# A change to a kernel

A Trainium2 kernel in raw Bass for eight cores. Each change is traced through the code before it is run; then its result is given, and at the end why.

## The inputs

From the reference program:

~~~python
D_MODEL = 1024
BATCH = 8
SEQ = 8192
DEPTH = 1
HEAD_DIM = 64
N_Q_HEADS = 8
N_KV_HEADS = 2
GQA_GROUP = N_Q_HEADS // N_KV_HEADS
D_ATTN = N_Q_HEADS * HEAD_DIM
D_KV = N_KV_HEADS * HEAD_DIM
D_CONV = D_MODEL - D_ATTN
D_MIX = D_ATTN + D_CONV
D_IN = D_ATTN + 2 * D_KV + 3 * D_CONV
WINDOW = 128
BLOCK = 128
CONV_WIDTH = 3
D_FF = 2816
ROPE_THETA = 10000.0
EPS = 1e-6
N_MOD = 6
def setup_inputs(seed: int = 0) -> dict:
    key = jax.random.key(seed)
    ks = jax.random.split(key, 20)
    f32 = jnp.float32
    nrm = lambda k, shape, scale: (jax.random.normal(k, shape, f32) * scale)
    gain = lambda k, shape: 1.0 + 0.05 * jax.random.normal(k, shape, f32)
    L = DEPTH
    return {
        "x": jax.random.normal(ks[0], (BATCH, SEQ, D_MODEL), f32),
        "c": jax.random.normal(ks[1], (BATCH, D_MODEL), f32),
        "positions": jnp.arange(SEQ, dtype=jnp.int32)[None, :]
                     + jax.random.randint(ks[2], (BATCH, 1), 0, 4096, dtype=jnp.int32),
        "ada_w": nrm(ks[3], (L, D_MODEL, N_MOD * D_MODEL), 0.5 * D_MODEL ** -0.5),
        "ada_b": nrm(ks[4], (L, N_MOD * D_MODEL), 0.02),
        "norm1_g": gain(ks[5], (L, D_MODEL)),
        "w_in": nrm(ks[6], (L, D_MODEL, D_IN), D_MODEL ** -0.5),
        "b_in": nrm(ks[7], (L, D_IN), 0.02),
        "conv_w": nrm(ks[8], (L, CONV_WIDTH, D_CONV), CONV_WIDTH ** -0.5),
        "attn_sinks": nrm(ks[9], (L, N_Q_HEADS), 0.5),
        "out_norm_attn_g": gain(ks[10], (L, D_ATTN)),
        "out_norm_conv_g": gain(ks[11], (L, D_CONV)),
        "w_o": nrm(ks[12], (L, D_MIX, D_MODEL), D_MIX ** -0.5),
        "norm2_g": gain(ks[13], (L, D_MODEL)),
        "w_up": nrm(ks[14], (L, D_MODEL, 2 * D_FF), D_MODEL ** -0.5),
        "ffn_conv_w": nrm(ks[15], (L, CONV_WIDTH, D_FF), CONV_WIDTH ** -0.5),
        "ffn_conv_b": nrm(ks[16], (L, D_FF), 0.02),
        "w_down": nrm(ks[17], (L, D_FF, D_MODEL), D_FF ** -0.5),
        "final_norm_g": gain(ks[18], (D_MODEL,)),
    }
~~~

## The kernel

This version passes the check below. Parts that the changes do not touch are left out, as marked.

~~~python
import math
from contextlib import ExitStack
import numpy as np
import concourse.bass as bass
import concourse.mybir as mybir
from concourse.bass_utils import run_bass_kernel_spmd
F32 = mybir.dt.float32
BF16 = mybir.dt.bfloat16
I32 = mybir.dt.int32
AF = mybir.ActivationFunctionType
ALU = mybir.AluOpType
D = 1024
DFF = 2816
NJ = DFF // 128
T = 512
EPS = 1e-6
C1 = 6.28125
C2 = 2 * math.pi - 6.28125
NWI = 2
NWU = 3
NWD = 8
A_KIND = ["q", "q", "q", "q", "k"] + ["xs", "gb", "gc"] * 4
DELTA = 0.10
MSPAN = 0.84
def staged(n, names, cost):
    for t in range(n + len(names) - 1):
        for s in range(len(names) - 1, -1, -1):
            if 0 <= t - s < n:
                yield names[s], t - s
        yield None, cost
def mixer_order(c):
# ... lines 32 to 38 left out
    yield None, 2.0
    yield "rstd1", 0
    yield None, 2.0
    yield from staged(4, ["xn1", "tr1", "ev1"], 2.5)
    yield from staged(21, ["win", "win_ev"], 2.2)
    yield from staged(5, ["rope_mm", "rope_ev"], 1.8)
    yield "css", 0
# ... lines 46 to 51 left out
    yield None, 2.0
    yield "rstd2", 0
    yield None, 2.0
    yield from staged(4, ["xn2", "tr2", "ev2"], 2.5)
def ffn_order(c):
    yield from staged(NJ, ["up", "conv", "gate"], 4.3)
    for ph in range(2):
        for j in range(NJ):
            yield "dn", ph * NJ + j
            yield None, 1.1
        for tt in range(4):
            yield "dn_ev", ph * 4 + tt
            if tt % 2 == 1:
                yield None, 1.0
    yield "sq3", 0
    yield None, 1.0
    yield "rstd3", 0
    yield None, 1.0
    for hf in range(2):
        yield "fin", hf
        yield None, 1.0
def schedule(NCH):
# ... lines 74 to 76 left out
    TF = sum(i for n, i in ffn_order(0) if n is None)
    TM = sum(i for n, i in mixer_order(0) if n is None)
# ... lines 79 to 101 left out
def score_tiles(c, qb):
    kbs = (["prev"] if c * 4 + qb > 0 else []) + ["cur"]
    return [(g, kb) for g in range(2) for kb in kbs]
def psum_uses(order):
    count = [0] * 8
    uses = {}
    def use(key, bank):
        uses[key] = (bank, count[bank])
        count[bank] += 1
# ... lines 111 to 115 left out
    for n, c, i in order:
# ... lines 117 to 130 left out
        elif n in ("atr", "wo"):
            use((n, c, i), 5 + i % 2)
        elif n == "tr2":
            use((n, c, i), [4, 7, 5, 6][i])
        elif n == "up":
            use(("gate", c, i), 2 * (i % 2))
            use(("val", c, i), 2 * (i % 2) + 1)
        elif n == "dn" and i % NJ == 0:
            for tt in range(4):
                use(("dn", c, (i // NJ) * 4 + tt), tt)
    return uses
def build_nc(S):
    NCH = S // T
    nc = bass.Bass("TRN2", target_bir_lowering=False)
    order = schedule(NCH)
    uses = psum_uses(order)
    def din(name, shape, dt=F32):
        return nc.dram_tensor(name, shape, dt, kind="ExternalInput").ap()
    x_d = din("x", [S, D])
# ... lines 150 to 172 left out
    out_d = nc.dram_tensor("out", [S, D], F32, kind="ExternalOutput").ap()
    ws_bf = nc.dram_tensor("ws_bf", [9 + NJ, 128, 8 * 256], BF16, kind="Internal").ap()
    wdn_bf = nc.dram_tensor("wdn_bf", [DFF, D], BF16, kind="Internal").ap()
    with ExitStack() as stack:
        def sb(name, shape, dt=F32):
            return stack.enter_context(nc.sbuf_tensor("sb_" + name, shape, dt))
        def sem(name):
            return stack.enter_context(nc.semaphore(name))
        ps = [stack.enter_context(nc.psum_tensor(f"ps{i}", [128, 512], F32)) for i in range(8)]
        psb = [p[:].bitcast(BF16) for p in ps]
        xin = [sb(f"xin{i}", [128, 4, D]) for i in range(2)]
        xn = [sb(f"xn{i}", [128, D], BF16) for i in range(2)]
        hTm = sb("hTm", [128, 8, T], BF16)
        hTf = sb("hTf", [128, 8, T], BF16)
        wsi = [sb(f"wsi{i}", [128, 8, 256], BF16) for i in range(NWI)]
        wsu = [sb(f"wsu{i}", [128, 8, 256], BF16) for i in range(NWU)]
        wdn = [sb(f"wdn{i}", [128, 512], BF16) for i in range(NWD)]
# ... lines 190 to 196 left out
        t1 = sb("t1", [128, T])
        t2 = sb("t2", [128, T])
        Vaug = [sb(f"Vaug{s}", [128, 4, 2, 65], BF16) for s in range(2)]
        maskb = [sb(f"maskb{i}", [128, T], BF16) for i in range(2)]
        pT = [sb(f"pT{i}", [128, T], BF16) for i in range(8)]
        yat = sb("yat", [128, 512])
        ynb = [sb(f"ynb{i}", [128, 512], BF16) for i in range(2)]
        xs_sb = [sb(f"xs_sb{i}", [128, T]) for i in range(2)]
        ub = [sb(f"ub{i}", [128, T + 2]) for i in range(2)]
        ucar = sb("ucar", [128, 4, 2])
        cbuf = [sb(f"cbuf{i}", [128, T]) for i in range(2)]
        ysq = [sb(f"ysq{i}", [128, T], BF16) for i in range(4)]
        ang, kf, rr, absr = xs_sb[0], xs_sb[1], cbuf[0], cbuf[1]
        yT = sb("yT", [128, 8, T], BF16)
        a1b = [sb(f"a1b{i}", [128, T]) for i in range(2)]
        fT = sb("fT", [128, NJ, T], BF16)
        gcar = sb("gcar", [128, NJ, 2])
        stt_ = sb("stt_", [128, 24])
        rs_v = sb("rs_v", [128, 24])
        rs_y = sb("rs_y", [128, 24])
        expo = sb("expo", [128, 8])
# ... lines 218 to 244 left out
        gcat = sb("gcat", [128, 8])
        fcw = sb("fcw", [128, NJ * 3])
        fcb = sb("fcb", [128, NJ])
        gfin_b = sb("gfin_b", [128, D])
        cst_f = a1b[0]
        ident_b = sb("ident_b", [128, 128], BF16)
        rperm_b = sb("rperm_b", [128, 128], BF16)
# ... lines 252 to 256 left out
        ps_full = [sem(f"ps{b}_full") for b in range(8)]
        ps_free = [sem(f"ps{b}_free") for b in range(8)]
# ... lines 259 to 263 left out
        d_wds = [sem(f"d_wdown_in{i}") for i in range(2)]
        d_wdo = [sem(f"d_wdown_out{i}") for i in range(2)]
        d_x = [[sem(f"d_x{i}{h}") for h in range(2)] for i in range(2)]
        d_out = [[sem(f"d_out{i}{h}") for h in range(2)] for i in range(2)]
        d_pos = sem("d_pos")
        d_wi = [sem(f"d_wsi{i}") for i in range(NWI)]
        d_wu = [sem(f"d_wsu{i}") for i in range(NWU)]
        d_wd = [sem(f"d_wdn{i}") for i in range(NWD)]
# ... lines 272 to 282 left out
        s_xn = sem("dve_xn")
        s_c0 = sem("act_conv0")
        s_ysq = sem("act_ysq")
        s_qk = sem("dve_qk")
        s_ynb = sem("dve_ynb")
        s_a1 = sem("act_a1")
        s_silu = sem("act_silu")
        s_wd = sem("pe_wdn")
        s_fin = sem("dve_fin")
        s_rstd = [sem(f"pool_rstd{w}") for w in range(3)]
        s_rsa = sem("pool_rstd_attn")
        v_seq = sem("dve_seq")
# ... lines 295 to 297 left out
        def freed(key):
            b, n = uses[key]
            return ps_free[b], n + 1
        def filled(key):
            b, n = uses[key]
            return ps_full[b], n + 1
        block = stack.enter_context(nc.Block())
        @block.tensor
        def _(e):
            def start_use(key):
                b, n = uses[key]
                if n > 0:
                    e.wait_ge(ps_free[b], n)
                return ps[b], psb[b], ps_full[b]
            e.wait_ge(s_const, 2)
            colv = {0: 0, 1: 1, 3: 2, 4: 3}
            for v in range(6):
                s = v % 2
                e.wait_ge(d_ada[s], 16 * (v // 2 + 1))
                if v in colv:
                    for oc in range(8):
                        col = colv[v] * 8 + oc
                        for kc in range(8):
                            ins = e.matmul(ps[0][:, col:col + 1], lhsT=adasb[s][:, kc, oc * 128:(oc + 1) * 128],
                                           rhs=ca_bf[:, kc:kc + 1], start=kc == 0, stop=kc == 7)
                    ins.then_inc(s_adaread if v < 4 else ps_full[0], 1)
                else:
                    for h in range(2):
                        p, _, full = start_use(("g", 0 if v == 2 else 1, h))
                        for kc in range(8):
                            ins = e.matmul(p[:, :], lhsT=ca_rep[:, kc, :], rhs=adasb[s][:, kc, h * 512:(h + 1) * 512],
                                           start=kc == 0, stop=kc == 7)
                        ins.then_inc(full, 1)
            for n, c, i in order:
                sK = c % 2
                if n in ("tr1", "tr2"):
                    m = (2 * c + (n == "tr2")) * 4 + i
                    e.wait_ge(s_xn, m + 1)
                    _, pb, full = start_use((n, c, i))
                    for kc in range(8):
                        ins = e.transpose(pb[:, kc * 128:(kc + 1) * 128], xn[i % 2][:, kc * 128:(kc + 1) * 128], ident_b[:])
                    ins.then_inc(full, 1)
                elif n == "win":
                    k = c * 9 + min(i // 2, 8)
# ... lines 342 to 344 left out
                    if i == 0:
                        e.wait_ge(*freed(("tr1", c, 3)))
                    p, _, full = start_use((n, c, i))
                    for kc in range(8):
# ... lines 349 to 405 left out
                elif n == "wo":
# ... lines 407 to 413 left out
                    for kc in range(8):
                        ins = e.matmul(p[:, :], lhsT=yT[:, kc, tt * 128:(tt + 1) * 128], rhs=Wo_sb[:, kc, h * 512:(h + 1) * 512],
                                       start=kc == 0, stop=kc == 7)
                    ins.then_inc(full, 1)
                elif n == "up":
                    k = c * NJ + i
                    e.wait_ge(d_wu[k % NWU], 16 * (k // NWU + 1))
                    if i == 0:
                        for tt in range(4):
                            e.wait_ge(*freed(("tr2", c, tt)))
                    for what, off in (("gate", 0), ("val", 128)):
                        p, _, full = start_use((what, c, i))
                        for kc in range(8):
                            ins = e.matmul(p[:, :], lhsT=wsu[k % NWU][:, kc, off:off + 128], rhs=hTf[:, kc, :],
                                           start=kc == 0, stop=kc == 7)
                        ins.then_inc(full, 1)
                elif n == "dn":
                    ph, j = divmod(i, NJ)
                    k = (c * 2 + ph) * NJ + j
                    e.wait_ge(d_wd[k % NWD], 16 * (k // NWD + 1))
                    if ph == 0:
                        e.wait_ge(*freed(("val", c, j)))
                    for tt in range(4):
                        if j == 0:
                            start_use(("dn", c, ph * 4 + tt))
                        ins = e.matmul(ps[tt][:, :], lhsT=fT[:, j, tt * 128:(tt + 1) * 128], rhs=wdn[k % NWD][:, :],
                                       start=j == 0, stop=j == NJ - 1)
                        if j == NJ - 1:
                            ins.then_inc(ps_full[tt], 1)
                    if j < NJ - 1:
                        ins.then_inc(s_wd, 1)
        @block.scalar
        def _(e):
            na = 0
            e.wait_ge(d_small, 18 * 16)
            e.activation(out=ca[:], in_=ccol[:], func=AF.Silu).then_inc(s_ca, 1)
            e.activation(out=esink[:], in_=sinks_b[:], func=AF.Exp).then_inc(s_ca, 1)
            for n, c, i in order:
                slot = c % 2
                if n == "trig":
# ... lines 454 to 457 left out
                    na += 1
                    e.activation(out=absr[:], in_=rr[:], func=AF.Abs).then_inc(a_seq, 1)
                    e.wait_ge(a_seq, na)
                    e.activation(out=cosT[:], in_=absr[:], func=AF.Sin, bias=halfpi[:, 0:1], scale=-1.0).then_inc(s_trig, 1)
                elif n == "sq1":
                    e.wait_ge(s_trig, c + 1)
                    for tt in range(4):
                        if tt % 2 == 0:
                            e.wait_ge(d_x[slot][tt // 2], 16 * (c // 2 + 1))
                        if 8 * c + tt > 0:
                            e.wait_ge(s_sq, 8 * c + tt)
                        e.activation(out=junk_m, in_=xin[slot][:, tt, :], func=AF.Square, scale=1.0 / 32,
# ... lines 470 to 480 left out
                elif n == "sq3":
                    for tt in range(4):
                        e.wait_ge(*freed(("dn", c, tt)))
                        e.wait_ge(*freed(("dn", c, 4 + tt)))
                        if tt == 0:
                            e.wait_ge(*freed(("val", c, NJ - 1)))
                        else:
                            e.wait_ge(s_sq3, 4 * c + tt)
                        e.activation(out=junk_f, in_=xin[slot][:, tt, :], func=AF.Square, scale=1.0 / 32,
                                     accum_out=stt_[:, 8 + tt:9 + tt]).then_inc(s_sq3, 1)
                elif n in ("ev1", "ev2"):
# ... lines 492 to 494 left out
                    key = ("tr1" if n == "ev1" else "tr2", c, i)
                    b, _ = uses[key]
                    e.wait_ge(*filled(key))
                    for kc in range(8):
                        ins = e.activation(out=hT[:, kc, i * 128:(i + 1) * 128], in_=psb[b][:, kc * 128:(kc + 1) * 128],
                                           func=AF.Identity, bias=sh[:, kc:kc + 1], scale=ac[:, kc:kc + 1])
                    ins.then_inc(ps_free[b], 1)
                elif n == "win_ev" and i < 17:
                    key = ("win", c, i)
# ... lines 504 to 506 left out
                    if kind in ("q", "k"):
                        e.wait_ge(*filled(key))
                        e.activation(out=qkraw[:, i, :], in_=ps[b][:, :], func=AF.Identity,
                                     bias=bcol[:, i:i + 1]).then_inc(ps_free[b], 1)
                    elif kind == "xs":
                        e.wait_ge(*filled(key))
# ... lines 513 to 520 left out
                    else:
                        e.wait_ge(*freed(key))
                        e.activation(out=ysq[cc][:], in_=yT[:, 4 + cc, :], func=AF.Square).then_inc(s_ysq, 1)
                elif n == "sc":
                    for k in range(len(score_tiles(c, i))):
                        key = ("sc", c, i * 4 + k)
                        b, _ = uses[key]
                        e.wait_ge(*filled(key))
                        e.activation(out=pT[(i * 4 + k) % 8][:], in_=ps[b][:, :], func=AF.Exp,
                                     scale=0.125).then_inc(ps_free[b], 1)
                elif n == "anorm":
                    e.wait_ge(*freed(("pv", c, 2 * i + 1)))
# ... lines 533 to 537 left out
                elif n == "aev":
                    key = ("atr", c, i)
                    b, _ = uses[key]
                    e.wait_ge(*filled(key))
                    e.activation(out=yT[:, 0:4, i * 128:(i + 1) * 128],
                                 in_=psb[b][:, 0:512].rearrange("p (k t) -> p k t", k=4),
                                 func=AF.Copy).then_inc(ps_free[b], 1)
                elif n == "conv":
                    k = c * NJ + i
                    key = ("gate", c, i)
                    b, _ = uses[key]
                    e.wait_ge(*filled(key))
                    if i >= 2:
                        e.wait_ge(*freed(("val", c, i - 2)))
                    elif c > 0 and i == 1:
                        e.wait_ge(s_sq3, 4 * c)
                    e.activation(out=a1b[i % 2][:], in_=ps[b][:, :], func=AF.Identity, bias=fcb[:, i:i + 1],
                                 scale=fcw[:, i * 3 + 2:i * 3 + 3]).then_inc(s_a1, 1)
                elif n == "gate":
                    e.wait_ge(*freed(("gate", c, i)))
                    e.activation(out=a1b[i % 2][:], in_=a1b[i % 2][:], func=AF.Silu).then_inc(s_silu, 1)
        @block.vector
        def _(e):
            nv = 0
# ... lines 562 to 570 left out
            e.memset(expo[:, 0:4], -0.5)
            e.memset(expo[:, 4:8], 0.5)
            e.memset(ucar[:].rearrange("p a b -> p (a b)"), 0.0)
            e.memset(gcar[:].rearrange("p a b -> p (a b)"), 0.0)
            for s in range(2):
                e.memset(Vaug[s][:].rearrange("p a b c -> p (a b c)"), 1.0)
                for g in range(2):
# ... lines 578 to 581 left out
            for gi in range(2):
                for h in range(2):
                    b, _ = uses[("g", gi, h)]
                    e.wait_ge(*filled(("g", gi, h)))
                    e.tensor_tensor(out=g_b[gi][:, h * 512:(h + 1) * 512], in0=ps[b][:, :],
                                    in1=g_b[gi][:, h * 512:(h + 1) * 512], op=ALU.add).then_inc(ps_free[b], 1)
# ... lines 588 to 613 left out
            for n, c, i in order:
# ... lines 615 to 630 left out
                elif n == "rope_b":
                    e.wait_ge(v_seq, nv)
                    e.scalar_tensor_tensor(out=rr[:], in0=kf[:], scalar=-C1, in1=ang[:], op0=ALU.mult, op1=ALU.add).then_inc(v_seq, 1)
                    e.wait_ge(v_seq, nv + 1)
                    e.scalar_tensor_tensor(out=rr[:], in0=kf[:], scalar=-C2, in1=rr[:], op0=ALU.mult, op1=ALU.add).then_inc(v_seq, 1)
                    e.wait_ge(v_seq, nv + 2)
                    nv += 2
                    e.tensor_scalar(out=rr[:], in0=rr[:], scalar1=3.1415925, scalar2=-3.1415925, op0=ALU.min,
                                    op1=ALU.max).then_inc(s_rr, 1)
                elif n in ("xn1", "xn2"):
                    w = int(n == "xn2")
                    m = (2 * c + w) * 4 + i
                    if i == 0:
                        e.wait_ge(s_rstd[w], c + 1)
                    if m >= 2:
                        cm, wm, tm = (m - 2) // 8, (m - 2) // 4 % 2, (m - 2) % 4
                        e.wait_ge(*filled(("tr2" if wm else "tr1", cm, tm)))
                    e.tensor_scalar(out=xn[i % 2][:], in0=xin[slot][:, i, :], scalar1=rs_y[:, 4 * w + i:4 * w + i + 1],
                                    scalar2=None, op0=ALU.mult).then_inc(s_xn, 1)
                elif n == "win_ev" and i >= 17:
                    key = ("win", c, i)
                    b, _ = uses[key]
                    e.wait_ge(*filled(key))
                    e.tensor_tensor(out=Vaug[sK][:, i - 17, :, 0:64], in0=ps[b][:, 0:128].rearrange("p (g d) -> p g d", g=2),
                                    in1=bv_b[:].rearrange("p (g d) -> p g d", g=2), op=ALU.add).then_inc(ps_free[b], 1)
                elif n == "win_ev" and A_KIND[i] == "gb":
                    key = ("win", c, i)
# ... lines 658 to 732 left out
                elif n == "ayn":
# ... lines 734 to 738 left out
                    e.tensor_scalar(out=ynb[i % 2][:], in0=yat[:], scalar1=rs_y[:, 12 + i:13 + i],
                                    scalar2=rc_i[:, i:i + 1], op0=ALU.mult, op1=ALU.mult).then_inc(s_ynb, 1)
                elif n == "wo_ev":
                    tt, h = divmod(i, 2)
                    key = ("wo", c, i)
                    b, _ = uses[key]
                    e.wait_ge(*filled(key))
                    xc = xin[slot][:, tt, h * 512:(h + 1) * 512]
                    e.scalar_tensor_tensor(out=xc, in0=ps[b][:, :], scalar=rs_y[:, 16 + tt:17 + tt], in1=xc,
                                           op0=ALU.mult, op1=ALU.add).then_inc(ps_free[b], 1)
                elif n == "conv":
                    b, _ = uses[("gate", c, i)]
                    a1 = a1b[i % 2]
                    w0 = fcw[:, i * 3:i * 3 + 1]
                    w1 = fcw[:, i * 3 + 1:i * 3 + 2]
                    e.wait_ge(s_a1, c * NJ + i + 1)
                    e.scalar_tensor_tensor(out=a1[:, 1:T], in0=ps[b][:, 0:T - 1], scalar=w1, in1=a1[:, 1:T],
                                           op0=ALU.mult, op1=ALU.add).then_inc(v_seq, 1)
                    e.wait_ge(v_seq, nv + 1)
                    e.scalar_tensor_tensor(out=a1[:, 2:T], in0=ps[b][:, 0:T - 2], scalar=w0, in1=a1[:, 2:T],
                                           op0=ALU.mult, op1=ALU.add).then_inc(v_seq, 1)
                    e.wait_ge(v_seq, nv + 2)
                    e.scalar_tensor_tensor(out=a1[:, 0:2], in0=gcar[:, i, 0:2], scalar=w0, in1=a1[:, 0:2],
                                           op0=ALU.mult, op1=ALU.add).then_inc(v_seq, 1)
                    e.wait_ge(v_seq, nv + 3)
                    e.scalar_tensor_tensor(out=a1[:, 0:1], in0=gcar[:, i, 1:2], scalar=w1, in1=a1[:, 0:1],
                                           op0=ALU.mult, op1=ALU.add).then_inc(v_seq, 1)
                    nv += 4
                    e.wait_ge(v_seq, nv)
                    e.tensor_copy(out=gcar[:, i, :], in_=ps[b][:, T - 2:T]).then_inc(ps_free[b], 1)
                elif n == "gate":
                    b, _ = uses[("val", c, i)]
                    e.wait_ge(s_silu, c * NJ + i + 1)
                    e.wait_ge(*filled(("val", c, i)))
                    if c == 0 and i == 0:
                        for s in range(2):
                            e.wait_ge(d_wdo[s], 16 * (NJ // 2))
                    e.tensor_tensor(out=fT[:, i, :], in0=a1b[i % 2][:], in1=ps[b][:, :], op=ALU.mult).then_inc(ps_free[b], 1)
                elif n == "dn_ev":
                    ph, tt = divmod(i, 4)
                    e.wait_ge(*filled(("dn", c, i)))
                    xc = xin[slot][:, tt, ph * 512:(ph + 1) * 512]
                    e.tensor_tensor(out=xc, in0=xc, in1=ps[tt][:, :], op=ALU.add).then_inc(ps_free[tt], 1)
                elif n == "fin":
                    e.wait_ge(s_rstd[2], c + 1)
                    for tt in (i * 2, i * 2 + 1):
                        e.scalar_tensor_tensor(out=xin[slot][:, tt, :], in0=xin[slot][:, tt, :], scalar=rs_y[:, 8 + tt:9 + tt],
                                               in1=gfin_b[:], op0=ALU.mult, op1=ALU.mult).then_inc(s_fin, 1)
        @block.gpsimd
        def _(e):
            np_ = 0
            def add_eps(cols, src, np_):
                e.tensor_scalar(out=rs_v[:, cols], in0=src, scalar1=EPS, scalar2=None, op0=ALU.add).then_inc(p_seq, 1)
                e.wait_ge(p_seq, np_ + 1)
                return np_ + 1
            def load_x(c, half):
                t0 = c * T + half * 256
                e.dma_start(out=xin[c % 2][:, half * 2:half * 2 + 2, :],
                            in_=x_d[t0:t0 + 256, :].rearrange("(t p) d -> p t d", p=128)).then_inc(d_x[c % 2][half], 16)
            def load_pos(c):
                e.dma_start(out=posi[:], in_=pos_d[0:1, c * T:(c + 1) * T].partition_broadcast(128)).then_inc(d_pos, 16)
            def ada_piece(v):
                e.dma_start(out=adasb[v % 2], in_=adaw_d[:, v * D:(v + 1) * D].rearrange("(k p) n -> p k n", p=128)
                            ).then_inc(d_ada[v % 2], 16)
# ... lines 803 to 821 left out
            if NCH > 1:
                e.wait_ge(*filled(("g", 1, 1)))
                for half in range(2):
                    load_x(1, half)
            e.wait_ge(s_const, 2)
            for n, c, i in order:
                if n == "trig" and c + 1 < NCH:
                    e.wait_ge(s_rr, c + 1)
                    load_pos(c + 1)
                elif n in ("rstd1", "rstd2", "rstd3"):
                    w = int(n[-1]) - 1
                    if w < 2:
                        e.wait_ge(s_sq, 8 * c + 4 * w + 4)
                        if c > 0:
                            e.wait_ge(s_xn, 8 * (c - 1) + 4 * w + 4)
                    else:
                        e.wait_ge(s_sq3, 4 * (c + 1))
# ... lines 839 to 854 left out
                elif n == "fin":
                    t0 = c * T + i * 256
                    e.wait_ge(s_fin, 4 * c + 2 * (i + 1))
                    e.dma_start(out=out_d[t0:t0 + 256, :].rearrange("(t p) d -> p t d", p=128),
                                in_=xin[c % 2][:, i * 2:(i + 1) * 2, :]).then_inc(d_out[c % 2][i], 16)
                    if c + 2 < NCH:
                        e.wait_ge(d_out[c % 2][i], 16 * (c // 2 + 1))
                        load_x(c + 2, i)
            for s in range(2):
                for h in range(2):
                    if NCH > s:
                        e.wait_ge(d_out[s][h], 16 * ((NCH - s + 1) // 2))
        @block.sync
        def _(e):
            def small(dst, src):
                e.dma_start(out=dst, in_=src).then_inc(d_small, 16)
# ... lines 871 to 903 left out
            def load_wi(k):
                c, p = divmod(k, 9)
                if c == 0:
                    e.wait_ge(d_cwi[p // 3], 16)
                if k >= NWI:
                    c0, p0 = divmod(k - NWI, 9)
                    e.wait_ge(*filled(("win", c0, 20 if p0 == 8 else 2 * p0 + 1)))
                e.dma_start(out=wsi[k % NWI][:], in_=ws_bf[p].rearrange("p (k n) -> p k n", k=8)).then_inc(d_wi[k % NWI], 16)
            def load_wu(k):
                c, j = divmod(k, NJ)
                if c == 0:
                    e.wait_ge(d_cwu[j // 4], 16)
                if k >= NWU:
                    e.wait_ge(*filled(("val", *divmod(k - NWU, NJ))))
                e.dma_start(out=wsu[k % NWU][:], in_=ws_bf[9 + j].rearrange("p (k n) -> p k n", k=8)).then_inc(d_wu[k % NWU], 16)
            def load_wd(k):
                cp, j = divmod(k, NJ)
                c, ph = divmod(cp, 2)
                if k >= NWD:
                    cp0, j0 = divmod(k - NWD, NJ)
                    if j0 < NJ - 1:
                        e.wait_ge(s_wd, cp0 * (NJ - 1) + j0 + 1)
                    else:
                        e.wait_ge(*filled(("dn", cp0 // 2, cp0 % 2 * 4 + 3)))
                e.dma_start(out=wdn[k % NWD][:], in_=wdn_bf[j * 128:(j + 1) * 128, ph * 512:(ph + 1) * 512]
                            ).then_inc(d_wd[k % NWD], 16)
            for s in range(2):
                e.wait_ge(d_wdo[s], 16 * (NJ // 2))
            issued = {"wi": 0, "wu": 0, "wd": 0}
            for n, c, i in order:
                if n == "win" and i % 2 == 0 and i < 17:
                    upto = min(c * 9 + i // 2 + NWI, 9 * NCH)
                    for k in range(issued["wi"], upto):
                        load_wi(k)
                    issued["wi"] = max(issued["wi"], upto)
                elif n == "up":
                    upto = min(c * NJ + i + NWU, NJ * NCH)
                    for k in range(issued["wu"], upto):
                        load_wu(k)
                    issued["wu"] = max(issued["wu"], upto)
# ... lines 944 to 949 left out
def _host_consts():
# ... lines 951 to 963 left out
    invf = np.tile(inv, 4)[:, None].astype(np.float32)
    return ident, rperm, masks, invf
def _col(v):
    v = np.asarray(v, dtype=np.float32)
    return np.ascontiguousarray(v.reshape(-1, 128).T)
# ... lines 969 to 992 left out
    gate = w_up[:, :DFF].reshape(8, 128, NJ, 128)
    val = w_up[:, DFF:].reshape(8, 128, NJ, 128)
# ... lines 995 to 1001 left out
    fcw = np.ascontiguousarray(fw.reshape(3, NJ, 128).transpose(2, 1, 0)).reshape(128, NJ * 3)
    fcb = _col(np.asarray(ffn_conv_b[0], f))
# ... lines 1004 to 1027 left out
def run(x, c, positions, shared, n_cores, S):
    nc = build_nc(S)
    in_maps = []
    for b in range(n_cores):
        m = dict(shared)
        m["x"] = np.ascontiguousarray(np.asarray(x[b], np.float32))
        m["pos"] = np.ascontiguousarray(np.asarray(positions[b], np.int32)[None, :])
        m["ccol"] = _col(np.asarray(c[b], np.float32))
        in_maps.append(m)
    res = run_bass_kernel_spmd(nc, in_maps, core_ids=list(range(n_cores)))
    return np.stack([np.asarray(r["out"], np.float32) for r in res.results], axis=0), res
def kernel(x, c, positions, ada_w, ada_b, norm1_g, w_in, b_in, conv_w, attn_sinks, out_norm_attn_g, out_norm_conv_g,
           w_o, norm2_g, w_up, ffn_conv_w, ffn_conv_b, w_down, final_norm_g):
    x = np.asarray(x)
    B, S, _ = x.shape
    shared = _prep_shared(ada_w, ada_b, norm1_g, w_in, b_in, conv_w, attn_sinks, out_norm_attn_g, out_norm_conv_g, w_o,
                          norm2_g, w_up, ffn_conv_w, ffn_conv_b, w_down, final_norm_g)
    out, _ = run(x, np.asarray(c), np.asarray(positions), shared, B, S)
    return out.astype(np.float32)
~~~

## The check

Each version is built for the chip and then run in the instruction-level simulator with its race detector on. The run must end, and the outputs must be finite and agree with the reference within bounds. A version can fail by a data race, a semaphore race, a deadlock, NaN or inf, wrong values, a read of memory that it has not written, or a refusal by the build. The simulator fills memory that was never written with NaN and refuses most reads of bytes that still belong to an earlier tile.

## Change 1, to the kernel above

~~~diff
--- before.py
+++ after.py
@@ -17,8 +17,10 @@
 C1 = 6.28125
 C2 = 2 * math.pi - 6.28125
 NWI = 2
-NWU = 3
+NWU = 4
+NA1 = 3
 NWD = 8
+DNB = 4
 A_KIND = ["q", "q", "q", "q", "k"] + ["xs", "gb", "gc"] * 4
 DELTA = 0.10
 MSPAN = 0.84
@@ -39,7 +41,10 @@
     yield None, 2.0
     yield "rstd1", 0
     yield None, 2.0
-    yield from staged(4, ["xn1", "tr1", "ev1"], 2.5)
+    for i in range(4):
+        yield "xn1", i
+        yield None, 1.2
+    yield from staged(4, ["tr1", "ev1"], 2.2)
     yield from staged(21, ["win", "win_ev"], 2.2)
     yield from staged(5, ["rope_mm", "rope_ev"], 1.8)
     yield "css", 0
@@ -52,13 +57,28 @@
     yield None, 2.0
     yield "rstd2", 0
     yield None, 2.0
-    yield from staged(4, ["xn2", "tr2", "ev2"], 2.5)
+    for i in range(4):
+        yield "xn2", i
+        yield None, 1.2
+    yield from staged(4, ["tr2", "ev2"], 2.2)
 def ffn_order(c):
-    yield from staged(NJ, ["up", "conv", "gate"], 4.3)
+    for t in range(NJ + 3):
+        if t >= 3:
+            yield "mul", t - 3
+        if t < NJ:
+            yield "gate", t
+        if t in (1, 2):
+            yield "ldx", t - 1
+        if 1 <= t < NJ + 1:
+            yield "val", t - 1
+            yield "conv", t - 1
+        if 2 <= t < NJ + 2:
+            yield "silu", t - 2
+        yield None, 3.6 if 0 < t < NJ else 1.8 if t <= NJ else 0.5
     for ph in range(2):
-        for j in range(NJ):
+        for j in range(0, NJ, DNB):
             yield "dn", ph * NJ + j
-            yield None, 1.1
+            yield None, 1.1 * min(DNB, NJ - j)
         for tt in range(4):
             yield "dn_ev", ph * 4 + tt
             if tt % 2 == 1:
@@ -132,9 +152,10 @@
             use((n, c, i), 5 + i % 2)
         elif n == "tr2":
             use((n, c, i), [4, 7, 5, 6][i])
-        elif n == "up":
-            use(("gate", c, i), 2 * (i % 2))
-            use(("val", c, i), 2 * (i % 2) + 1)
+        elif n == "gate":
+            use((n, c, i), i % 2)
+        elif n == "val":
+            use((n, c, i), 2 + i % 2)
         elif n == "dn" and i % NJ == 0:
             for tt in range(4):
                 use(("dn", c, (i // NJ) * 4 + tt), tt)
@@ -181,7 +202,6 @@
         ps = [stack.enter_context(nc.psum_tensor(f"ps{i}", [128, 512], F32)) for i in range(8)]
         psb = [p[:].bitcast(BF16) for p in ps]
         xin = [sb(f"xin{i}", [128, 4, D]) for i in range(2)]
-        xn = [sb(f"xn{i}", [128, D], BF16) for i in range(2)]
         hTm = sb("hTm", [128, 8, T], BF16)
         hTf = sb("hTf", [128, 8, T], BF16)
         wsi = [sb(f"wsi{i}", [128, 8, 256], BF16) for i in range(NWI)]
@@ -198,8 +218,10 @@
         t2 = sb("t2", [128, T])
         Vaug = [sb(f"Vaug{s}", [128, 4, 2, 65], BF16) for s in range(2)]
         maskb = [sb(f"maskb{i}", [128, T], BF16) for i in range(2)]
-        pT = [sb(f"pT{i}", [128, T], BF16) for i in range(8)]
-        yat = sb("yat", [128, 512])
+        pT_all = sb("pT", [128, 8, T], BF16)
+        pT = [pT_all[:, i, :] for i in range(8)]
+        xn = [pT_all[:, 2 * i:2 * i + 2, :].rearrange("p a t -> p (a t)") for i in range(4)]
+        yat = t1
         ynb = [sb(f"ynb{i}", [128, 512], BF16) for i in range(2)]
         xs_sb = [sb(f"xs_sb{i}", [128, T]) for i in range(2)]
         ub = [sb(f"ub{i}", [128, T + 2]) for i in range(2)]
@@ -208,9 +230,11 @@
         ysq = [sb(f"ysq{i}", [128, T], BF16) for i in range(4)]
         ang, kf, rr, absr = xs_sb[0], xs_sb[1], cbuf[0], cbuf[1]
         yT = sb("yT", [128, 8, T], BF16)
-        a1b = [sb(f"a1b{i}", [128, T]) for i in range(2)]
+        a1b = [sb(f"a1b{i}", [128, T]) for i in range(NA1)]
         fT = sb("fT", [128, NJ, T], BF16)
         gcar = sb("gcar", [128, NJ, 2])
+        gfix = sb("gfix", [128, NJ, 2])
+        gtmp = sb("gtmp", [128, NJ, 1])
         stt_ = sb("stt_", [128, 24])
         rs_v = sb("rs_v", [128, 24])
         rs_y = sb("rs_y", [128, 24])
@@ -245,6 +269,7 @@
         gcat = sb("gcat", [128, 8])
         fcw = sb("fcw", [128, NJ * 3])
         fcb = sb("fcb", [128, NJ])
+        fcw3 = fcw[:].rearrange("p (j w) -> p j w", w=3)
         gfin_b = sb("gfin_b", [128, D])
         cst_f = a1b[0]
         ident_b = sb("ident_b", [128, 128], BF16)
@@ -264,6 +289,7 @@
         d_wds = [sem(f"d_wdown_in{i}") for i in range(2)]
         d_wdo = [sem(f"d_wdown_out{i}") for i in range(2)]
         d_x = [[sem(f"d_x{i}{h}") for h in range(2)] for i in range(2)]
+        d_xf = [[sem(f"d_xfirst{i}{h}") for h in range(2)] for i in range(2)]
         d_out = [[sem(f"d_out{i}{h}") for h in range(2)] for i in range(2)]
         d_pos = sem("d_pos")
         d_wi = [sem(f"d_wsi{i}") for i in range(NWI)]
@@ -286,6 +312,9 @@
         s_qk = sem("dve_qk")
         s_ynb = sem("dve_ynb")
         s_a1 = sem("act_a1")
+        s_car = sem("act_carry")
+        s_fix = sem("pool_carry")
+        s_fixc = sem("pool_fix")
         s_silu = sem("act_silu")
         s_wd = sem("pe_wdn")
         s_fin = sem("dve_fin")
@@ -331,11 +360,13 @@
             for n, c, i in order:
                 sK = c % 2
                 if n in ("tr1", "tr2"):
-                    m = (2 * c + (n == "tr2")) * 4 + i
-                    e.wait_ge(s_xn, m + 1)
+                    if i == 0:
+                        e.wait_ge(s_xn, 8 * c + (8 if n == "tr2" else 4))
                     _, pb, full = start_use((n, c, i))
-                    for kc in range(8):
-                        ins = e.transpose(pb[:, kc * 128:(kc + 1) * 128], xn[i % 2][:, kc * 128:(kc + 1) * 128], ident_b[:])
+                    for kc in (2 * i, 2 * i + 1):
+                        for tt in range(4):
+                            col = (kc % 2) * T + tt * 128
+                            ins = e.transpose(pb[:, col:col + 128], xn[tt][:, kc * 128:(kc + 1) * 128], ident_b[:])
                     ins.then_inc(full, 1)
                 elif n == "win":
                     k = c * 9 + min(i // 2, 8)
@@ -415,33 +446,37 @@
                         ins = e.matmul(p[:, :], lhsT=yT[:, kc, tt * 128:(tt + 1) * 128], rhs=Wo_sb[:, kc, h * 512:(h + 1) * 512],
                                        start=kc == 0, stop=kc == 7)
                     ins.then_inc(full, 1)
-                elif n == "up":
+                elif n in ("gate", "val"):
                     k = c * NJ + i
-                    e.wait_ge(d_wu[k % NWU], 16 * (k // NWU + 1))
-                    if i == 0:
+                    if n == "gate":
+                        e.wait_ge(d_wu[k % NWU], 16 * (k // NWU + 1))
+                    if n == "gate" and i == 0:
                         for tt in range(4):
                             e.wait_ge(*freed(("tr2", c, tt)))
-                    for what, off in (("gate", 0), ("val", 128)):
-                        p, _, full = start_use((what, c, i))
-                        for kc in range(8):
-                            ins = e.matmul(p[:, :], lhsT=wsu[k % NWU][:, kc, off:off + 128], rhs=hTf[:, kc, :],
-                                           start=kc == 0, stop=kc == 7)
-                        ins.then_inc(full, 1)
+                    off = 0 if n == "gate" else 128
+                    p, _, full = start_use((n, c, i))
+                    for kc in range(8):
+                        ins = e.matmul(p[:, :], lhsT=wsu[k % NWU][:, kc, off:off + 128], rhs=hTf[:, kc, :],
+                                       start=kc == 0, stop=kc == 7)
+                    ins.then_inc(full, 1)
                 elif n == "dn":
-                    ph, j = divmod(i, NJ)
-                    k = (c * 2 + ph) * NJ + j
-                    e.wait_ge(d_wd[k % NWD], 16 * (k // NWD + 1))
-                    if ph == 0:
-                        e.wait_ge(*freed(("val", c, j)))
+                    ph, j0 = divmod(i, NJ)
+                    j1 = min(j0 + DNB, NJ)
                     for tt in range(4):
-                        if j == 0:
+                        if j0 == 0:
                             start_use(("dn", c, ph * 4 + tt))
-                        ins = e.matmul(ps[tt][:, :], lhsT=fT[:, j, tt * 128:(tt + 1) * 128], rhs=wdn[k % NWD][:, :],
-                                       start=j == 0, stop=j == NJ - 1)
-                        if j == NJ - 1:
-                            ins.then_inc(ps_full[tt], 1)
-                    if j < NJ - 1:
-                        ins.then_inc(s_wd, 1)
+                        for j in range(j0, j1):
+                            k = (c * 2 + ph) * NJ + j
+                            if tt == 0:
+                                e.wait_ge(d_wd[k % NWD], 16 * (k // NWD + 1))
+                                if ph == 0:
+                                    e.wait_ge(*freed(("val", c, j)))
+                            ins = e.matmul(ps[tt][:, :], lhsT=fT[:, j, tt * 128:(tt + 1) * 128], rhs=wdn[k % NWD][:, :],
+                                           start=j == 0, stop=j == NJ - 1)
+                            if j == NJ - 1:
+                                ins.then_inc(ps_full[tt], 1)
+                            elif tt == 3:
+                                ins.then_inc(s_wd, 1)
         @block.scalar
         def _(e):
             na = 0
@@ -463,7 +498,10 @@
                     e.wait_ge(s_trig, c + 1)
                     for tt in range(4):
                         if tt % 2 == 0:
-                            e.wait_ge(d_x[slot][tt // 2], 16 * (c // 2 + 1))
+                            if c < 2:
+                                e.wait_ge(d_xf[c][tt // 2], 16)
+                            else:
+                                e.wait_ge(d_x[slot][tt // 2], 16 * (c // 2))
                         if 8 * c + tt > 0:
                             e.wait_ge(s_sq, 8 * c + tt)
                         e.activation(out=junk_m, in_=xin[slot][:, tt, :], func=AF.Square, scale=1.0 / 32,
@@ -495,8 +533,8 @@
                     key = ("tr1" if n == "ev1" else "tr2", c, i)
                     b, _ = uses[key]
                     e.wait_ge(*filled(key))
-                    for kc in range(8):
-                        ins = e.activation(out=hT[:, kc, i * 128:(i + 1) * 128], in_=psb[b][:, kc * 128:(kc + 1) * 128],
+                    for kc in (2 * i, 2 * i + 1):
+                        ins = e.activation(out=hT[:, kc, :], in_=psb[b][:, (kc % 2) * T:(kc % 2 + 1) * T],
                                            func=AF.Identity, bias=sh[:, kc:kc + 1], scale=ac[:, kc:kc + 1])
                     ins.then_inc(ps_free[b], 1)
                 elif n == "win_ev" and i < 17:
@@ -526,7 +564,7 @@
                         key = ("sc", c, i * 4 + k)
                         b, _ = uses[key]
                         e.wait_ge(*filled(key))
-                        e.activation(out=pT[(i * 4 + k) % 8][:], in_=ps[b][:, :], func=AF.Exp,
+                        e.activation(out=pT[(i * 4 + k) % 8], in_=ps[b][:, :], func=AF.Exp,
                                      scale=0.125).then_inc(ps_free[b], 1)
                 elif n == "anorm":
                     e.wait_ge(*freed(("pv", c, 2 * i + 1)))
@@ -544,18 +582,23 @@
                                  func=AF.Copy).then_inc(ps_free[b], 1)
                 elif n == "conv":
                     k = c * NJ + i
-                    key = ("gate", c, i)
-                    b, _ = uses[key]
-                    e.wait_ge(*filled(key))
-                    if i >= 2:
-                        e.wait_ge(*freed(("val", c, i - 2)))
-                    elif c > 0 and i == 1:
+                    b, _ = uses[("gate", c, i)]
+                    e.wait_ge(*filled(("gate", c, i)))
+                    if k >= NA1:
+                        e.wait_ge(*freed(("val", *divmod(k - NA1, NJ))))
+                    if c > 0 and i < NA1 and k % NA1 == 1:
                         e.wait_ge(s_sq3, 4 * c)
-                    e.activation(out=a1b[i % 2][:], in_=ps[b][:, :], func=AF.Identity, bias=fcb[:, i:i + 1],
+                    e.activation(out=a1b[k % NA1][:], in_=ps[b][:, :], func=AF.Identity, bias=fcb[:, i:i + 1],
                                  scale=fcw[:, i * 3 + 2:i * 3 + 3]).then_inc(s_a1, 1)
-                elif n == "gate":
+                    if c > 0 and i == 0:
+                        e.wait_ge(s_fixc, 2 * c)
+                    e.activation(out=gcar[:, i, :], in_=ps[b][:, T - 2:T], func=AF.Copy).then_inc(s_car, 1)
+                elif n == "silu":
+                    k = c * NJ + i
                     e.wait_ge(*freed(("gate", c, i)))
-                    e.activation(out=a1b[i % 2][:], in_=a1b[i % 2][:], func=AF.Silu).then_inc(s_silu, 1)
+                    if c > 0:
+                        e.wait_ge(s_fix, k - NJ + 1)
+                    e.activation(out=a1b[k % NA1][:], in_=a1b[k % NA1][:], func=AF.Silu).then_inc(s_silu, 1)
         @block.vector
         def _(e):
             nv = 0
@@ -571,7 +614,6 @@
             e.memset(expo[:, 0:4], -0.5)
             e.memset(expo[:, 4:8], 0.5)
             e.memset(ucar[:].rearrange("p a b -> p (a b)"), 0.0)
-            e.memset(gcar[:].rearrange("p a b -> p (a b)"), 0.0)
             for s in range(2):
                 e.memset(Vaug[s][:].rearrange("p a b c -> p (a b c)"), 1.0)
                 for g in range(2):
@@ -639,13 +681,11 @@
                                     op1=ALU.max).then_inc(s_rr, 1)
                 elif n in ("xn1", "xn2"):
                     w = int(n == "xn2")
-                    m = (2 * c + w) * 4 + i
                     if i == 0:
                         e.wait_ge(s_rstd[w], c + 1)
-                    if m >= 2:
-                        cm, wm, tm = (m - 2) // 8, (m - 2) // 4 % 2, (m - 2) % 4
-                        e.wait_ge(*filled(("tr2" if wm else "tr1", cm, tm)))
-                    e.tensor_scalar(out=xn[i % 2][:], in0=xin[slot][:, i, :], scalar1=rs_y[:, 4 * w + i:4 * w + i + 1],
+                    if i == 0 and n == "xn1" and c > 0:
+                        e.wait_ge(*filled(("tr2", c - 1, 3)))
+                    e.tensor_scalar(out=xn[i], in0=xin[slot][:, i, :], scalar1=rs_y[:, 4 * w + i:4 * w + i + 1],
                                     scalar2=None, op0=ALU.mult).then_inc(s_xn, 1)
                 elif n == "win_ev" and i >= 17:
                     key = ("win", c, i)
@@ -747,33 +787,26 @@
                     e.scalar_tensor_tensor(out=xc, in0=ps[b][:, :], scalar=rs_y[:, 16 + tt:17 + tt], in1=xc,
                                            op0=ALU.mult, op1=ALU.add).then_inc(ps_free[b], 1)
                 elif n == "conv":
+                    k = c * NJ + i
+                    a1 = a1b[k % NA1]
                     b, _ = uses[("gate", c, i)]
-                    a1 = a1b[i % 2]
-                    w0 = fcw[:, i * 3:i * 3 + 1]
-                    w1 = fcw[:, i * 3 + 1:i * 3 + 2]
-                    e.wait_ge(s_a1, c * NJ + i + 1)
-                    e.scalar_tensor_tensor(out=a1[:, 1:T], in0=ps[b][:, 0:T - 1], scalar=w1, in1=a1[:, 1:T],
-                                           op0=ALU.mult, op1=ALU.add).then_inc(v_seq, 1)
-                    e.wait_ge(v_seq, nv + 1)
-                    e.scalar_tensor_tensor(out=a1[:, 2:T], in0=ps[b][:, 0:T - 2], scalar=w0, in1=a1[:, 2:T],
-                                           op0=ALU.mult, op1=ALU.add).then_inc(v_seq, 1)
-                    e.wait_ge(v_seq, nv + 2)
-                    e.scalar_tensor_tensor(out=a1[:, 0:2], in0=gcar[:, i, 0:2], scalar=w0, in1=a1[:, 0:2],
-                                           op0=ALU.mult, op1=ALU.add).then_inc(v_seq, 1)
-                    e.wait_ge(v_seq, nv + 3)
-                    e.scalar_tensor_tensor(out=a1[:, 0:1], in0=gcar[:, i, 1:2], scalar=w1, in1=a1[:, 0:1],
-                                           op0=ALU.mult, op1=ALU.add).then_inc(v_seq, 1)
-                    nv += 4
+                    e.wait_ge(s_a1, k + 1)
+                    e.scalar_tensor_tensor(out=a1[:, 1:T], in0=ps[b][:, 0:T - 1], scalar=fcw[:, i * 3 + 1:i * 3 + 2],
+                                           in1=a1[:, 1:T], op0=ALU.mult, op1=ALU.add).then_inc(v_seq, 1)
+                    nv += 1
                     e.wait_ge(v_seq, nv)
-                    e.tensor_copy(out=gcar[:, i, :], in_=ps[b][:, T - 2:T]).then_inc(ps_free[b], 1)
-                elif n == "gate":
+                    e.wait_ge(s_car, k + 1)
+                    e.scalar_tensor_tensor(out=a1[:, 2:T], in0=ps[b][:, 0:T - 2], scalar=fcw[:, i * 3:i * 3 + 1],
+                                           in1=a1[:, 2:T], op0=ALU.mult, op1=ALU.add).then_inc(ps_free[b], 1)
+                elif n == "mul":
+                    k = c * NJ + i
                     b, _ = uses[("val", c, i)]
-                    e.wait_ge(s_silu, c * NJ + i + 1)
+                    e.wait_ge(s_silu, k + 1)
                     e.wait_ge(*filled(("val", c, i)))
                     if c == 0 and i == 0:
                         for s in range(2):
                             e.wait_ge(d_wdo[s], 16 * (NJ // 2))
-                    e.tensor_tensor(out=fT[:, i, :], in0=a1b[i % 2][:], in1=ps[b][:, :], op=ALU.mult).then_inc(ps_free[b], 1)
+                    e.tensor_tensor(out=fT[:, i, :], in0=a1b[k % NA1][:], in1=ps[b][:, :], op=ALU.mult).then_inc(ps_free[b], 1)
                 elif n == "dn_ev":
                     ph, tt = divmod(i, 4)
                     e.wait_ge(*filled(("dn", c, i)))
@@ -794,7 +827,7 @@
             def load_x(c, half):
                 t0 = c * T + half * 256
                 e.dma_start(out=xin[c % 2][:, half * 2:half * 2 + 2, :],
-                            in_=x_d[t0:t0 + 256, :].rearrange("(t p) d -> p t d", p=128)).then_inc(d_x[c % 2][half], 16)
+                            in_=x_d[t0:t0 + 256, :].rearrange("(t p) d -> p t d", p=128)).then_inc(d_xf[c % 2][half], 16)
             def load_pos(c):
                 e.dma_start(out=posi[:], in_=pos_d[0:1, c * T:(c + 1) * T].partition_broadcast(128)).then_inc(d_pos, 16)
             def ada_piece(v):
@@ -828,6 +861,23 @@
                 if n == "trig" and c + 1 < NCH:
                     e.wait_ge(s_rr, c + 1)
                     load_pos(c + 1)
+                elif n == "conv":
+                    k = c * NJ + i
+                    if c > 0:
+                        e.wait_ge(*freed(("gate", c, i)))
+                        e.tensor_tensor(out=a1b[k % NA1][:, 0:2], in0=a1b[k % NA1][:, 0:2], in1=gfix[:, i, :],
+                                        op=ALU.add).then_inc(s_fix, 1)
+                elif n == "silu" and i == NJ - 1 and c + 1 < NCH:
+                    w0, w1 = fcw3[:, :, 0:1], fcw3[:, :, 1:2]
+                    e.wait_ge(s_car, (c + 1) * NJ)
+                    if c > 0:
+                        e.wait_ge(s_fix, c * NJ)
+                    e.tensor_tensor(out=gfix[:, :, 1:2], in0=gcar[:, :, 1:2], in1=w0, op=ALU.mult)
+                    e.tensor_tensor(out=gfix[:, :, 0:1], in0=gcar[:, :, 0:1], in1=w0, op=ALU.mult)
+                    e.tensor_tensor(out=gtmp[:], in0=gcar[:, :, 1:2], in1=w1, op=ALU.mult).then_inc(s_fixc, 1)
+                    e.wait_ge(s_fixc, 2 * c + 1)
+                    e.tensor_tensor(out=gfix[:, :, 0:1], in0=gfix[:, :, 0:1], in1=gtmp[:], op=ALU.add).then_inc(s_fixc, 1)
+                    e.wait_ge(s_fixc, 2 * c + 2)
                 elif n in ("rstd1", "rstd2", "rstd3"):
                     w = int(n[-1]) - 1
                     if w < 2:
@@ -857,9 +907,6 @@
                     e.wait_ge(s_fin, 4 * c + 2 * (i + 1))
                     e.dma_start(out=out_d[t0:t0 + 256, :].rearrange("(t p) d -> p t d", p=128),
                                 in_=xin[c % 2][:, i * 2:(i + 1) * 2, :]).then_inc(d_out[c % 2][i], 16)
-                    if c + 2 < NCH:
-                        e.wait_ge(d_out[c % 2][i], 16 * (c // 2 + 1))
-                        load_x(c + 2, i)
             for s in range(2):
                 for h in range(2):
                     if NCH > s:
@@ -936,8 +983,13 @@
                     for k in range(issued["wi"], upto):
                         load_wi(k)
                     issued["wi"] = max(issued["wi"], upto)
-                elif n == "up":
-                    upto = min(c * NJ + i + NWU, NJ * NCH)
+                elif n == "ldx" and 0 < c < NCH - 1:
+                    e.wait_ge(d_out[(c + 1) % 2][i], 16 * ((c + 1) // 2))
+                    t0 = (c + 1) * T + i * 256
+                    e.dma_start(out=xin[(c + 1) % 2][:, i * 2:i * 2 + 2, :],
+                                in_=x_d[t0:t0 + 256, :].rearrange("(t p) d -> p t d", p=128)).then_inc(d_x[(c + 1) % 2][i], 16)
+                elif n == "val":
+                    upto = min(c * NJ + i + NWU + 1, NJ * NCH)
                     for k in range(issued["wu"], upto):
                         load_wu(k)
                     issued["wu"] = max(issued["wu"], upto)
~~~

### Trace

1. Hunks in order.
 - Constants: NWU 3 to 4, new NA1 = 3, DNB = 4.
 - mixer_order: four xn events, then staged tr/ev, for both norms.
 - ffn_order: gate t, ldx, val t-1, conv t-1, silu t-2, mul t-3; dn in groups of four.
 - psum_uses: gate on banks 0/1, val on banks 2/3.
 - Buffers: xn aliases pT, yat aliases t1, third a1b, gfix, gtmp, fcw3 view.
 - Semaphores: d_xf, s_car, s_fix, s_fixc.
 - PE: transposes by kc pair; gate and val split; grouped dn.
 - ACT: sq1 waits, ev by kc, conv plus carry copy into gcar, silu.
 - DVE: gcar memset removed; xn waits; conv cut to two operations; mul.
 - Pool: load_x posts d_xf; carry add and gfix computation; reload removed from fin.
 - SP: ldx loads x; weight loads move to "val".

2. Space. wsu adds 4096 bytes and a1b adds 2048. The old xn removes 4096 and yat removes 2048. gfix is 176 and gtmp 88, so growth is about 264 bytes per partition.

3. Does xn over pT lose data? `xn[i]` covers pT[2i] and pT[2i+1], 1024 bf16 each, in one contiguous tensor. xn1(c) waits `filled(("tr2", c - 1, 3))`. "sc" writes pT after a score matmul that PE issues after tr1, and the Trainium skill's TensorE page has matmuls complete in program order. xn2 waits s_rstd[1], which follows s_sq, the wo evictions, and PE's wo after all pv reads. The alias is ordered.

4. Transpose layout. For i = 0, kc is 0 and 1; columns are (kc%2)*512 + tt*128, up to 1024 bf16, one 2 KiB bank. ACT reads `(kc % 2) * T` for T columns into hT[:, kc, :], so bias and scale by kc still match the partitions. The s_xn waits are 8c+4 and 8c+8; four increments per norm give exactly these. Gate 0 waits all four tr2 frees.

5. yat over t1. Rope results feed scores, which feed pv, so yat is written after t1 is consumed. The next chunk's rope_ev follows xn1, rstd1 and sq1, and sq1 stands behind anorm on ACT. The rope lines are left out; for rope_ev these dependences close it.

6. x loads. Chunks 0 and 1 post d_xf once each to 16. ldx runs for 0 < c < NCH-1: at c = 1 it waits d_out[0][i] ≥ 16, chunk 0's store, then posts d_x[0][i] = 16. sq1(2) waits 16*(2//2) = 16. At c = 2 it waits d_out[1] ≥ 16 and sq1(3) waits 16. At c = 3, d_out[0] ≥ 32. A later store on one d_out follows the reload through sq1, rstd and s_fin, so the increments stay ordered. Chunk NCH-1 is loaded during c = NCH-2.

7. Gate weights. At c = 0, val 0 brings SP to load k = 0..4; the first four need no slot, and k = 4 waits val 0 filled. At val 21, upto reaches NJ+4, so the next chunk's first four slots are loaded before ldx blocks SP. load_wu(k) waits val k-4, the last reader of the slot. No cycle appears.

8. Down projection. Groups begin at 0, 4, 8, 12, 16, 20. Within a group s_wd is incremented at tt = 3 in ascending j, giving 21 per phase, as `cp0 * (NJ - 1) + j0 + 1` expects. j = 21 posts ps_full instead. The SP trigger for wd is left out. Each bank starts once, at j = 0, so accumulations do not clear each other.

9. FFN slots. Gate k waits the free of gate k-2, and that conv comes at t = k-1. Val k needs mul k-2 at t = k+1, which precedes val in that tick. Conv k writes a1b[k%3] after `freed(("val", *divmod(k - NA1, NJ)))`; for k = 3 that is mul 0 at t = 3, before conv 3 at t = 4. junk_f's placement is left out; `k % NA1 == 1` waits s_sq3, consistent with a1b[1].

10. Carry values. Does the removed memset leave a read of unwritten gcar? At c = 0 Pool adds nothing, and all first reads of gcar follow s_car ≥ 22. gfix[1] = w0·g[-1]; gfix[0] = w0·g[-2] + w1·g[-1], which is the three-tap boundary. s_fixc gains two per chunk; ACT waits 2c before overwriting gcar[0]. s_fix for k = 22 is 1, matching silu's `k - NJ + 1`. Operands are SBUF only, legal on Pool.

11. Does the carry copy share its bank safely? ACT runs `e.activation(out=a1b[k % NA1][:], in_=ps[b][:, :]` with `.then_inc(s_a1, 1)`, then `e.activation(out=gcar[:, i, :], in_=ps[b][:, T - 2:T]` with s_car. DVE waits only `e.wait_ge(s_a1, k + 1)` before reading `ps[b][:, 0:T - 1]`. `e.wait_ge(s_car, k + 1)` stands after that first operation and covers only the second. For k = 0, both engines address bank 0 across all partitions once s_a1 = 1. At c > 0, i = 0, the s_fixc wait only delays ACT and adds no relation to DVE.

12. Can anything else order the pair? DVE's first operation posts v_seq, which ACT does not await; ACT's copy posts s_car, awaited too late. In the old code the tail copy sat on DVE, so bank reads were serial. The PSUM page of the Trainium skill names ScalarE-read against VectorE-read on one bank and quadrant as PSUM_COLLISION, with wrong data for readers. The pair occurs for every k, and bytes T-2 overlap as well. Whether the detector counts two reads as a conflict is not settled by the code.

13. Remaining look. Freeing the gate bank is safe, since s_car precedes the second operation. Pool's add waits the gate free, hence both DVE writes. Weighing: counts, slots and values close; the unordered ACT and DVE reads of the gate bank are the only fault found and recur on every tile. The likely failure is a PSUM bank conflict; a detector that ignores read pairs would let this version through.

Verdict before the run: it fails with a data race (chance of passing: 46 in 100).

### Result

The version failed with a data race.

~~~text
PsumBankConflict: PSUM bank conflict (core 0): DVE READ(ps0) and the earlier Activation READ(ps0) both use PSUM bank 0, partitions 0-31, and nothing orders them: the earlier instruction is Activation instruction #70 and engine DVE is only synchronized with Activation instructions through #69.
Prior Instruction I-20043 : ACT Activation out=[dt.float32@sb_gcar_set:[[44, 128], [1, 2]]] in=[dt.float32@ps0_set+510:[[512, 128], [1, 2]], 0, 1, 0] func=ActivationFunctionType.Copy  update:S[act_carry]++1
Current Instruction I-25288 : DVE TensorScalarPtr out=[dt.float32@sb_a1b0_set+1:[[512, 128], [1, 511]]] in=[dt.float32@ps0_set:[[512, 128], [1, 511]], dt.float32@sb_fcw_set+1:[[66, 128], [1, 1]], dt.float32@sb_a1b0_set+1:[[512, 128], [1, 511]]] op0=AluOpType.mult reverse0=False op1=AluOpType.add reverse1=False apply_transpose=False is_tensor_scalar_addr=False is_scalar_tensor_tensor=True is_tensor_tensor_scan=False negate_second_output=False  update:S[dve_seq]++1
~~~

## Trying a fix

Step 11 already found this fault. Activation #70 is the `act_carry` copy reading ps0+510; DVE, synchronized through #69, reads ps0. A repair must order that copy before both DVE reads, so `e.wait_ge(s_car, k + 1)` belongs before the first one.

~~~diff
--- before.py
+++ after.py
@@ -792,9 +792,9 @@
                     b, _ = uses[("gate", c, i)]
                     e.wait_ge(s_a1, k + 1)
+                    e.wait_ge(s_car, k + 1)
                     e.scalar_tensor_tensor(out=a1[:, 1:T], in0=ps[b][:, 0:T - 1], scalar=fcw[:, i * 3 + 1:i * 3 + 2],
                                            in1=a1[:, 1:T], op0=ALU.mult, op1=ALU.add).then_inc(v_seq, 1)
                     nv += 1
                     e.wait_ge(v_seq, nv)
-                    e.wait_ge(s_car, k + 1)
                     e.scalar_tensor_tensor(out=a1[:, 2:T], in0=ps[b][:, 0:T - 2], scalar=fcw[:, i * 3:i * 3 + 1],
                                            in1=a1[:, 2:T], op0=ALU.mult, op1=ALU.add).then_inc(ps_free[b], 1)
~~~

The copy now completes before DVE touches the gate bank, for every k. No count or space changes. The copy's own wait on `s_fixc` depends on the previous chunk's Pool work, never on the first DVE operation of the same k, so no cycle forms. The remaining risk is a second fault hidden so far, in the later carry work, the x reload or the aliases whose neighbours are left out; the traced counts make that less likely than a pass. Chance of passing: 80 in 100.

The patched version passed the check.

The run confirms that ordering ACT's tail copy before DVE's first read removes the reported conflict, and no other fault showed; the patched version was not run on a chip. The patch cures the fault. It gives up the overlap of that copy with DVE's first operation, which now also waits through `s_fixc` at c > 0, i = 0. The wait on `s_a1` stays and still orders DVE behind ACT's write of the `a1b` tile. The try said that a repair must put the copy before both DVE reads; that is one order that works. The copy could also run after them, if the bank were freed only after the copy.

## Why change 1 failed

The deciding rule is in the Trainium skill's PSUM page: two engines may not access one bank and quadrant at once, reads included. The page measured ScalarE-read with VectorE-read raising `PSUM_COLLISION`, with readers mostly getting wrong data, so the failing version's results on a chip could be wrong when the two overlap. Before the change the tail copy sat on DVE, so after `s_a1` the bank had no ACT reader left.

The trace in hindsight. The forecast before the run was right, and by the real cause. Steps 11 and 12 decided it, and they hold. The doubt left in step 12, whether two reads count as a conflict, is settled by the message: they do. The patched version passed with one changed place, so the check found no fault in slots, counts or carries; that says nothing of the chip. Steps 3 (`s_sq` after the wo evictions), 5 (rope), 8 (the wd trigger) and 9 (`junk_f`) rested partly on left-out lines.

To carry over. When a second ScalarE read of a PSUM bank is added after the instruction whose semaphore releases VectorE to that bank, check that waits order the added read against each VectorE access to the same bank and quadrant, on one side or the other, since reads against reads collide too. Where VectorE comes second, its first access must wait for the last ScalarE access.
